# A change to a kernel

A Trainium2 kernel in Tile. Each change is traced through the code before it is run; then its result is given, and at the end why.

## The inputs

From the reference program:

~~~python
D_MODEL = 1024
BATCH = 1
SEQ = 512
DEPTH = 2
GRID_W = 64
CTX_LEN = 256
HEAD_DIM = 64
MIX_WIDTH = D_MODEL
A_HEADS = MIX_WIDTH // (2 * HEAD_DIM)
A_WIDTH = A_HEADS * HEAD_DIM
DECAY_LORA = 64
ICLR_LORA = 64
GATE_LORA = 128
B_HEADS = MIX_WIDTH // (2 * HEAD_DIM)
B_KV_HEADS = 2
WINDOW = 128
BLOCK = 128
C_HEADS = MIX_WIDTH // (2 * HEAD_DIM)
NA_KH = 8
NA_KW = 16
NA_QC = 16
NA_KC = 32
D_HEADS = MIX_WIDTH // (2 * HEAD_DIM)
D_KV_HEADS = 2
D_FF = 4 * D_MODEL
ROPE_BASE = 10000.0
NORM_EPS = 1e-6
GN_EPS = 64e-5
NEG_INF = -1e30
ATTN_SCALE = HEAD_DIM ** -0.5
N_EVEN = (DEPTH + 1) // 2
N_ODD = DEPTH // 2
A_IN = 3 * A_WIDTH + 2 * DECAY_LORA + 2 * ICLR_LORA + GATE_LORA
B_IN = (B_HEADS + 2 * B_KV_HEADS) * HEAD_DIM
C_IN = 3 * C_HEADS * HEAD_DIM
D_IN = (D_HEADS + 2 * D_KV_HEADS) * HEAD_DIM
EVEN_IN = A_IN + B_IN
ODD_IN = C_IN + D_IN
kernel_name = "hybrid_rwkv7_window_natten_gqa_diffusion_trunk"
~~~

The reference program's inputs, by name, type and shape:

~~~text
x: float32 [1, 512, 1024]
c: float32 [1, 1024]
ctx: float32 [1, 256, 1024]
c_ctx: float32 [1024]
w_ada: float32 [2, 1024, 6144]
b_ada: float32 [2, 6144]
g_pre_mix: float32 [2, 1024]
g_post_mix: float32 [2, 1024]
g_pre_ff: float32 [2, 1024]
g_post_ff: float32 [2, 1024]
w_in_even: float32 [1, 1024, 2688]
w_in_odd: float32 [1, 1024, 2304]
w_out: float32 [2, 1024, 1024]
w_ff1: float32 [2, 1024, 4096]
w_ff2: float32 [2, 4096, 1024]
a_mu_prev: float32 [1, 1920]
a_mu_next: float32 [1, 1920]
a_w0: float32 [1, 2, 512]
a_w2: float32 [1, 2, 64, 512]
a_a0: float32 [1, 2, 512]
a_a2: float32 [1, 2, 64, 512]
a_g2: float32 [1, 128, 512]
a_k_k: float32 [1, 512]
a_k_a: float32 [1, 512]
a_r_k: float32 [1, 8, 64]
a_gn_w: float32 [1, 512]
a_gn_b: float32 [1, 512]
b_sink: float32 [1, 8]
c_rpb: float32 [1, 8, 15, 31]
d_q_gain: float32 [1, 64]
d_k_gain: float32 [1, 64]
~~~

## The kernel

This version passes the check below. Parts that the changes do not touch are left out, as marked.

~~~python
import itertools
import math
from contextlib import ExitStack, contextmanager
import numpy as np
import concourse.bass as bass
import concourse.tile as tile
from concourse import bass_utils, mybir
from concourse._compat import with_exitstack
F32 = mybir.dt.float32
F32R = mybir.dt.float32r
AF = mybir.ActivationFunctionType
ALU = mybir.AluOpType
AX = mybir.AxisListType
PSUM = bass.MemoryType.PSUM
DRAM = bass.MemoryType.DRAM
D = 1024
KT = 8
L = 512
CTX = 256
T = L + CTX
# ... lines 21 to 29 stand in the diff
C0 = 6
ORDERED = {mybir.EngineType.PE, mybir.EngineType.Activation, mybir.EngineType.DVE, mybir.EngineType.SP}
NP = 8
NCH = 12
FWD = [8, 9, 10, 11] + list(range(8))
BWD = [11, 10, 9, 8] + list(range(7, -1, -1))
VEC = {}
_n = 0
for _name, _w in [("c", 8), ("cc", 8), ("bada0", 48), ("bada1", 48), ("gpm", 16), ("gqm", 16), ("gpf", 16), ("gqf", 16),
                  ("mup", 15), ("mun", 15), ("w0", 8), ("a0", 8), ("kk", 4), ("ka", 4), ("rk", 4), ("gnw", 4),
                  ("gnb", 4), ("qg", 1), ("kg", 1), ("sink", 8)]:
    VEC[_name] = slice(_n, _n + _w)
    _n += _w
# ... lines 43 to 50 stand in the diff
def constants():
    con = np.zeros((128, NCON), np.float32)
    p = np.arange(128)
    con[:, CON["ident"]] = np.eye(128)
    blk = (p[:, None] // 64 == p[None, :] // 64).astype(np.float32)
    con[:, CON["bones"]] = blk
    con[:, CON["cent"]] = np.eye(128) - blk / 64.0
    con[:, CON["ones"]] = 1.0
    con[:, CON["bo2"]] = (p[:, None] // 64 == np.arange(2)[None]).astype(np.float32)
    s = p[:, None] % 64
# ... lines 61 to 67 stand in the diff
    col = (tok % 64).astype(np.float32)[None] * inv[:, None]
    ang = np.concatenate([row, col, row, col], 0)
    sgn = np.concatenate([-np.ones(32), np.ones(32)]).astype(np.float32)[:, None]
    rot = np.stack([np.tile(np.cos(ang), (2, 1)), np.tile(np.sin(ang) * sgn, (2, 1))], 1).astype(np.float32)
    j = np.arange(128)[None]
    q = p[:, None]
# ... lines 74 to 79 stand in the diff
        ws = np.clip(qc - 8, 0, 48)[:, None]
        kc = min(max(16 * m - 8, 0), 32) + np.arange(256)[None] % 32
        nm[:, i] = np.where((kc >= ws) & (kc < ws + 16), 0.0, NEG)[:, ::-1]
    return con, nm, rot
A_COL = [1536, 1664, 1792] + [b + 128 * p for p in range(4) for b in (0, 512, 1024)]
E_COL = A_COL + [1920 + 128 * j for j in range(4)] + [2432, 2560]
O_COL = [2048, 2176] + [1536 + 128 * j for j in range(4)] + [512 + 128 * j for j in range(4)] + \
        [1024 + 128 * j for j in range(4)] + [128 * j for j in range(4)]
ROT = np.concatenate([np.arange(16), 32 + np.arange(16), 16 + np.arange(16), 48 + np.arange(16)])
E_ROT = [1920 + 128 * j for j in range(4)] + [2432]
O_ROT = [2048] + [1536 + 128 * j for j in range(4)]
def layout(i):
# ... lines 92 to 94 left out
    def mt(w, cols, rot=()):
        w = w.reshape(KT, 128, -1)
        r2 = np.concatenate([ROT, 64 + ROT])
# ... lines 98 to 104 left out
    for l in range(2):
        put(f"bada{l}", fm(f["b_ada"][l]))
# ... lines 107 to 123 left out
    con, nm, rot = constants()
# ... lines 125 to 144 left out
def trunk(ctx: ExitStack, tc: tile.TileContext, xT, cT, vec_d, wada, we, wo_in, wout, wf1, wf2, lw2_d, la2_d, lg2_d,
          rpb_d, con_d, nm_d, rot_d, out):
    nc = tc.nc
    V, S, G, PE = nc.vector, nc.scalar, nc.gpsimd, nc.tensor
    tt, ts, stt = V.tensor_tensor, V.tensor_scalar, V.scalar_tensor_tensor
    def act(o, i, f=AF.Copy, **k):
        return S.activation(o, i, f, **k)
    def pool(name, bufs=1, **k):
        return tc.tile_pool(name=name, bufs=bufs, reuse_waits="tile", **k)
    cp = ctx.enter_context(pool("cp"))
    sp = ctx.enter_context(pool("sp", 4))
    dp = ctx.enter_context(pool("dp", space=DRAM))
    con = cp.tile([128, CON["tri"].start], F32, name="con")
# ... lines 158 to 160 left out
    C = {k: con[:, s] for k, s in CON.items() if k != "tri"}
    VV = {k: vec[:, s] for k, s in VEC.items()}
    ident = C["ident"]
    PS = [None, None, None]
    @contextmanager
    def psum(n1, n2, n3=0):
        with ExitStack() as es:
            for q, n in enumerate((n1, n2, n3)):
                PS[q] = PS[q] if q == 2 else None
                if n:
                    PS[q] = es.enter_context(pool(f"ps{q}", n, space=PSUM))
            yield
# ... lines 173 to 176 left out
    def wide():
        return PS[1].tile([128, 1024], F32, name="b2")
    def aux():
        return PS[2].tile([128, 512], F32, name="ax")
    def split(o_hi, o_lo, x, eng=V):
        act(o_hi, x)
        eng.tensor_tensor(o_lo, x, o_hi.bitcast(F32), op=ALU.subtract)
    class Stream:
        def __init__(self, wp, srcs, raws, n, cols=None):
            self.wp, self.srcs, self.raws, self.n = wp, srcs, raws, n
            self.raw, self.got, self.taken = [], [], 0
        def load(self):
            while len(self.raw) < len(self.srcs) and len(self.raw) < len(self.got) + self.raws:
                t = self.wp.tile([128, KT, 128], F32, name="w_raw", bufs=self.raws)
                src = self.srcs[len(self.raw)]
                nc.sync.dma_start(t if len(src.shape) == 3 else t.rearrange("p a b -> p (a b)"), src)
                self.raw.append(t)
        def ahead(self, n, more=True, eng=V):
            while len(self.got) < min(len(self.srcs), self.taken + n):
                if more or len(self.raw) == len(self.got):
                    self.load()
                hi = self.wp.tile([128, KT, 128], F32R, name="w_hi", bufs=self.n)
                lo = self.wp.tile([128, KT, 128], F32R, name="w_lo", bufs=self.n)
                split(hi, lo, self.raw[len(self.got)], eng)
                self.raw[len(self.got)] = None
                self.got.append((hi, lo))
            if more:
                self.load()
# ... lines 205 to 212 left out
        G.tensor_tensor(dst, src, C["mhalf"][:, :n], op=ALU.pow)
# ... lines 214 to 229 left out
    def square_sum(pl, h, sq, nb=1):
# ... lines 231 to 243 left out
    def residual(pl, l, sub, c, o, acc, h, store, nxt=None):
        n = h.shape[2]
        res = []
# ... lines 247 to 253 left out
        if nxt:
# ... lines 255 to 258 left out
            yield from rstd_bcast(acc, n, res)
            yield from modulated(pl, h, res[1], n, l, sub, c, uh, ul, tok)
    si = cp.tile([128, KT, 32], F32, name="si")
    V.memset(si, 0.0)
# ... lines 263 to 266 left out
    tt(si.rearrange("p k c -> p c k")[:, 0:2], th.rearrange("p (c k) -> p c k", c=2), cc.rearrange("p (c k) -> p c k", c=2), op=ALU.mult)
    mod = cp.tile([128, 2, 48, 2], F32, name="mod")
    def ada(wa, n, mk, which, eng):
        todo = [wada[l, q, kp] for l, q in which for kp in range(4)]
        got = []
        def load():
            if todo:
                w = wa.tile([128, 2, 512], F32, name="w_raw")
                eng.dma_start(w, todo.pop(0))
                got.append(w)
        for _ in range(n - 1):
            load()
        yield
        for l, q in which:
            ps = mk()
            for kp in range(4):
                w = got.pop(0)
                for k in range(2):
                    for j in range(4):
                        PE.matmul(ps[32 * j:32 * j + 32, 0:128], si[:, 2 * kp + k, :], w[:, k, j * 128:(j + 1) * 128],
                                  start=kp + k == 0, stop=kp == 3 and k == 1)
                yield
                load()
            rows = sp.tile([128, 128], F32, name="adar", bufs=2)
            act(rows, ps[:, 0:128])
            yield
            pt = ps[:, 256:264]
            PE.matmul(pt, rows, C["sel"], start=True, stop=True)
# ... lines 295 to 300 stand in the diff
    def mods(l, sub, which, ks=slice(0, KT)):
        m = mod[:, l].rearrange("p (s k) c -> p s k c", s=6)
        pre, post = (("gpm", "gqm"), ("gpf", "gqf"))[sub]
        for c in range(2):
            if which == "pre":
                V.tensor_copy(sh[:, l, sub, c, ks], m[:, 3 * sub, ks, c])
                stt(gg[:, l, sub, c, ks], m[:, 3 * sub + 1, ks, c], 1.0, VV[pre][:, l * 8:l * 8 + 8][:, ks], op0=ALU.add, op1=ALU.mult)
            else:
                tt(go[:, l, sub, c], m[:, 3 * sub + 2, :, c], VV[post][:, l * 8:l * 8 + 8], op=ALU.mult)
# ... lines 310 to 312 left out
    scr = dp.tile([21, 128, T], F32, name="scr")
    hsc = dp.tile([128, KT, T], F32, name="hsc")
    mixd = dp.tile([KT, 128, T], F32, name="mixd")
# ... lines 316 to 319 left out
    tt(om, VV["mup"], VV["mun"], op=ALU.add)
    ts(om, om, -1.0, 1.0, op0=ALU.mult, op1=ALU.add)
    def heads_rstd(pl, x, n, ops, out, name="t0", bufs=2, slow=0, **k):
# ... lines 323 to 325 left out
        for _ in range(slow):
            yield
        pc = one()
        for t in range(nt):
            PE.matmul(pc[:, 2 * t:2 * t + 2], sq[:, t * 128:(t + 1) * 128], C["bo2"], start=True, stop=True)
        n12 = sp.tile([128, 12], F32, name="n12")
        ops(n12[:, :2 * nt], pc[:, 0:2 * nt])
        r12 = sp.tile([128, 12], F32, name="r12")
        pow_mhalf(r12[:, :2 * nt], n12[:, :2 * nt], 2 * nt)
        for _ in range(1 + slow):
            yield
        rx = pl.tile([128, 12, 64], F32, name=name, bufs=bufs)
        V.tensor_copy(rx[:, :2 * nt, :], r12[:, :2 * nt].unsqueeze(2).to_broadcast([128, 2 * nt, 64]))
        for _ in range(slow):
# ... lines 340 to 348 left out
    def product(w, uh, ul, a, b, step=8):
        hi, lo = w
        ps = one()
# ... lines 352 to 357 left out
    def columns(W, ms, uh, ul, done, parts=lambda m: ((0, L), (L, T))):
# ... lines 359 to 393 left out
    def vtok(pl, vfm, nt=6):
        v = pl.tile([128, nt, 128], F32, name="v")
        pt = wide()
# ... lines 397 to 412 left out
    def soft_t(P, n, PT, mk):
        h = (n + 1) // 2 if n > 4 else n
        for k0, k1 in ((0, h), (h, n)):
            if k1 > k0:
                pt = mk()
# ... lines 418 to 420 left out
    def attend(pl, items, mk, nmax):
# ... lines 422 to 427 left out
        def values():
            (_, _, _, n, v, put), pts, rs = vals
            po = mk()
            for k in range(n):
                for h in range(2):
                    PE.matmul(po[h * 64:h * 64 + 64, 0:128], v(h, k), pts[h][:, k], start=k == 0, stop=k == n - 1)
            PE.transpose(po[:, 128:256], rs.rearrange("p h v -> p (h v)"), ident)
            rb = pl.tile([128, 128], F32, name="rb")
            act(rb, po[:, 128:256])
            put(po[:, 0:128], rb)
        def advance(it):
            nonlocal soft, vals
            new = ([], sp.tile([128, 2], F32, name="sm")) if it else None
# ... lines 441 to 453 left out
            if it:
# ... lines 455 to 457 left out
                new = (new[0], rs)
# ... lines 459 to 498 left out
    def units_b(bt):
        env = {}
        def unit(jp):
            if jp == 0:
                env["rot"] = rot_table(bt)
                env["tri"] = bt.tile([128, 256], F32, name="tri")
# ... lines 505 to 522 left out
            gs = slice(g * 64, g * 64 + 64)
# ... lines 524 to 564 left out
    def units_d(dt, scr, out):
        env = {}
        def unit(jp):
# ... lines 568 to 589 left out
            gs = slice(g * 64, g * 64 + 64)
# ... lines 591 to 618 left out
    def units_c(ct, nm, need, begun, mk, out):
        def unit(pr):
# ... lines 621 to 646 left out
            pt = wide()
# ... lines 648 to 651 left out
            pt = mk()
# ... lines 653 to 677 left out
    def ffstream(wp, l):
        srcs = [wout[l, m] for m in range(KT)]
        for b in range(8):
            srcs += [w[l, 4 * b + j] for w in (wf1, wf2) for j in range(4)]
        return Stream(wp, srcs + ([wo_in[m] for m in range(6)] if l == 0 else []), 2, 8)
# ... lines 683 to 708 left out
        return dict(lw2=lw2, la2=la2, scan=scan, w0h=w0h, kkh=kkh, kah=kah, oka=oka, ldc=ldc, E=E, wl=wl, al=al)
# ... lines 710 to 721 left out
    def prep(p, R, rt, iv, sts, res):
# ... lines 723 to 735 left out
        E, EI, IC = R["E"], [], []
        for d in range(2):
# ... lines 738 to 753 left out
            IC.append(lora(R["la2"], R["al"], R["w0h"][:, 8 + d * 4 + p:8 + d * 4 + p + 1], rt.tile([128, T], F32, name=f"ic{d}")))
# ... lines 755 to 761 left out
        XI = st.tile([128, NCH, 2, 64], F32, name="XI")
        xv = XI.rearrange("p c h t -> p (c h) t")
        wc = st.tile([128, 2, NCH + 1], F32, name="wc")
        AR = st.tile([128, NCH, 4, 64], F32, name="ar")
        BK = [st.tile([128, NCH, 128], F32, name=f"bk{d}") for d in range(2)]
        side = lambda d: (slice(0, 64), slice(64, 128))[::1 - 2 * d]
        rev = lambda a, d: a[:, :, ::-1] if d else a
        PARTS = (((slice(0, 4), slice(8, 12)), (slice(4, 12), slice(0, 8))), ((slice(None, None, -1), slice(0, 12)),))
        for d in range(2):
# ... lines 771 to 777 left out
            tt(rev(bk[:, :, side(d)[0]], d), c3(be), c3(EI[d]), op=ALU.mult)
            yield
        for s0 in (0, 4, 8):
            pg = wide().rearrange("p (h c t) -> p h c t", h=2, t=64)
            for c in range(4):
                for d in range(2):
                    for h in range(2):
                        hs = slice(h * 64, h * 64 + 64)
                        PE.matmul(pg[d * 64:d * 64 + 64, h, c, :], BK[d][hs, (FWD, BWD)[d][s0 + c], side(d)[0]], AR[hs, s0 + c, d, :], start=True, stop=True)
            tt(XI[:, s0:s0 + 4].rearrange("p c h t -> p h c t"), pg[:, :, 0:4],
               C["mab"].unsqueeze(1).unsqueeze(1).to_broadcast([128, 2, 4, 64]), op=ALU.mult)
            yield
        for d in range(2):
            for b in range(2):
                o = d * 64 + b * 32
                i0 = d * 48 + b * 24
                nc.sync.dma_start(nscr[p, i0:i0 + 24].rearrange("i s t -> s i t"), xv[o:o + 32, :, 32 * b:32 * b + 32])
        N = iv.tile([128, 32, 32], F32, name="N")
        nc.sync.dma_start(N[0:96], nscr[p])
        X = iv.tile([128, 32, 32], F32, name="X")
        G.memset(X[0:96], 0.0)
        G.memset(X[0:96].rearrange("p a b -> p (a b)")[:, 0::33], 1.0)
        for d in range(2):
            for st_, ch in PARTS[d]:
                act(wc[:, d, 1:][:, st_], E[d][:, ch, 1 if d else 64])
            act(IC[d], IC[d], AF.Identity, scale=R["kah"][:, p:p + 1], bias=R["oka"][:, p:p + 1])
            yield QUIET
        kds = st.tile([128, T], F32, name="kds")
        for d in range(2):
            kd = tmp() if d else kds
            G.tensor_tensor(kd, IC[d], k, op=ALU.mult)
            yield QUIET
            tt(rev(BK[d][:, :, side(d)[1]], d), c3(kd), c3(EI[d]), op=ALU.mult)
            yield QUIET
            for st_, ch in PARTS[d]:
                tt(AR[:, st_, 2 + d], c3(r)[:, ch], E[d][:, ch, 1:65], op=ALU.mult)
# ... lines 814 to 819 stand in the diff
            pr = iv.tile([128, 256], F32, name="pr")
            tv = pr[0:96, 0:a * b].rearrange("p (i t) -> p i t", t=b)
            tt(tv, X[0:96, 0:a, s:s + 1].to_broadcast([96, a, b]), N[0:96, s:s + 1, s + 1:32].to_broadcast([96, a, b]), op=ALU.mult)
            tt(X[0:96, 0:a, s + 1:32], X[0:96, 0:a, s + 1:32], tv, op=ALU.add)
            if s % 2:
                yield QUIET if s > QS else None
        V.tensor_copy(N[0:96].rearrange("p s i -> p i s"), X[0:96])
        nc.sync.dma_start(xscr[p], X[0:96])
        nc.sync.dma_start(tscr[p], N[0:96])
        w1 = rt.tile([128, T], F32, name="xw")
        for d in range(2):
            for b in range(2):
                o = d * 64 + b * 32
# ... lines 833 to 839 stand in the diff
            for i in range(12):
                for o in (0, 64):
                    PE.matmul(pw[o + 32:o + 64, i * 32:i * 32 + 32], xv[o:o + 32, 12 * q + i, 32:64], w1[o:o + 32, (12 * q + i) * 32:(12 * q + i) * 32 + 32], start=True, stop=True)
            for o in (0, 64):
                act(w1[o + 32:o + 64, q * 384:q * 384 + 384], pw[o + 32:o + 64, 0:384])
            yield
        for q in range(2):
            pw = one()
            for i in range(12):
                for o in (0, 64):
                    PE.matmul(pw[o:o + 32, i * 32:i * 32 + 32], w1[o + 32:o + 64, (12 * q + i) * 32:(12 * q + i) * 32 + 32], xv[o + 32:o + 64, 12 * q + i, 32:64], start=True, stop=True)
            for o in (0, 64):
# ... lines 852 to 894 stand in the diff
                    PE.matmul(pa[half(1 - d), h, i], BK[d][half(h), ch[d][NB * b + i], half(1 - d)], AR[half(h), NB * b + i, d], start=True, stop=True)
            tt(AK, pa, C["mab"].unsqueeze(1).unsqueeze(1).to_broadcast([128, 2, NB, 64]), op=ALU.mult)
            pr = wide().rearrange("p (h x) -> p h x", h=2)[:, :, 0:NB * 128].rearrange("p h (x t) -> p h x t", t=64)
            for d in range(2):
                for i in range(NB):
# ... lines 900 to 915 stand in the diff
                    PE.matmul(pu[half(d), i, h], XI[half(d), NB * b + i, h], XA[half(d), i, h], start=True, stop=True)
# ... lines 917 to 979 stand in the diff
        nc.sync.dma_start(v, scr[3 + 3 * p + 2])
        yv = y.rearrange("p c (h f) -> p (c h) f", h=2)
        yf = y.rearrange("p c f -> p (c f)")
        sq = ct.tile([128, T], F32, name="t", bufs=2)
        act(sq, yf, AF.Square)
        pb = wide()
        for a, b in ((0, L), (L, T)):
            PE.matmul(pb[:, a:b], C["bones"], kds[:, a:b], start=True, stop=True)
        yield
        n12 = sp.tile([128, 12], F32, name="n12")
        V.tensor_reduce(n12, sq.rearrange("p (c f) -> p c f", f=64), axis=AX.X, op=ALU.add)
        ts(n12, n12, 1.0 / 64, 64e-5, op0=ALU.mult, op1=ALU.add)
        r12 = sp.tile([128, 12], F32, name="r12")
        pow_mhalf(r12, n12, 12)
        yield
        bv = v
        tt(bv, pb[:, :T], v, op=ALU.mult)
        yield
        tt(yv, yv, r12.unsqueeze(2).to_broadcast([128, 12, 64]), op=ALU.mult)
        yield
        pt = wide()
        for j in range(6):
            PE.transpose(pt[:, j * 128:(j + 1) * 128], y[:, j, :], ident)
        stt(bv, pt[:, :T], VV["gnw"][:, p:p + 1], bv, op0=ALU.mult, op1=ALU.add)
        yield
        pg = wide()
        for a, b in ((0, L), (L, T)):
            PE.matmul(pg[:, a:b], gate[0][:, p * 128:(p + 1) * 128], gate[1][:, a:b], start=True, stop=True)
        stt(bv, bv, VV["gnb"][:, p:p + 1], pg[:, :T], op0=ALU.add, op1=ALU.mult)
        nc.scalar.dma_start(mixd[p], bv)
        yield
    def bonus(p, ct, res, gate, dst):
        kds = res[p][4]
        v = ct.tile([128, T], F32, name="t", bufs=2)
        nc.sync.dma_start(v, scr[3 + 3 * p + 2])
        pb = wide()
        for a, b in ((0, L), (L, T)):
            PE.matmul(pb[:, a:b], C["bones"], kds[:, a:b], start=True, stop=True)
        tt(dst, pb[:, :T], v, op=ALU.mult)
        yield
        pg = wide()
        for a, b in ((0, L), (L, T)):
            PE.matmul(pg[:, a:b], gate[0][:, p * 128:(p + 1) * 128], gate[1][:, a:b], start=True, stop=True)
        g = ct.tile([128, T], F32, name="g")
        act(g, pg[:, :T])
        p3w["gate"] = g
        yield
    def mix_last(p, y, ct, dst, g, mk):
# ... lines 1028 to 1034 left out
        for a, b in ((0, 256), (256, T)):
# ... lines 1036 to 1038 left out
            pt = mk()
# ... lines 1040 to 1044 left out
    def drain(*gs, fill=lambda: None):
        gs = list(gs)
# ... lines 1047 to 1051 left out
    mixs = [ExitStack() for _ in range(4)]
    res = {}
    p3w = {}
    preps = {}
    sts = [mixs[0].enter_context(pool("st0")), None]
    def until(g, mark):
        for t in g:
            if t == mark:
                return
            yield t
    def front(p):
        if p < 4:
            preps[p] = prep(p, R, rt, iv, sts, res)
            yield from until(preps[p], FRONT)
# ... lines 1066 to 1069 left out
    early = None
    with psum(2, 2), pool("pat", 2, space=PSUM) as pat, pool("wp", side="right") as wp, pool("ub", 1, side="right") as ub:
        uh, ul = utiles(ub)
        ms = [19, 20, 15, 16, 17, 18] + list(range(15))
        W = Stream(wp, [we[m] for m in ms], 2, 3)
# ... lines 1075 to 1115 left out
        with tc.manual_schedule(engines=ORDERED):
# ... lines 1117 to 1123 left out
            ad = {q: ada(wa0, 5, one, [(0, q)], nc.sync) for q in (0, 2, 1, 3)}
# ... lines 1125 to 1187 left out
        R = mix_setup(mixs[1].enter_context(pool("rc")))
        btx = ExitStack()
        with pool("po", 1, side="right") as pp:
            bt = btx.enter_context(pool("bt", 1, side="right"))
            cur = {}
            def done(m, a, b, ps):
# ... lines 1194 to 1202 left out
                if b == T:
                    nc.scalar.dma_start(scr[m], o)
            for n, m in enumerate(ms[:3]):
                done(m, 0, L, first_ps[n])
            for n, m in enumerate(ms[:3]):
                ps = one()
                some(ps, ws[n], L, T, 0, KT)
                W.ahead(min(n + 1, 2))
                done(m, L, T, ps)
            cg = columns(W, ms[3:], uh, ul, done)
            for _ in range(C0):
                next(cg)
            mk = lambda: pat.tile([128, 512], F32, name="ax")
            ab = attend(bt, units(units_b(bt), 1), mk, 5)
            n, due = 24, 0.0
            while next(cg, "end") != "end":
                n += 1
                due += RATE1 if ab else RATE2
                while due >= 1:
                    due -= 1
                    if ab and next(ab, "end") == "end":
                        ab = None
                        btx.close()
                        rt, iv = (mixs[q].enter_context(pool(("rt", "iv")[q - 2])) for q in (2, 3))
                    if ab is None and n > 6 * 12 + 3:
                        if early is None:
                            mix_lora(R)
                            early = first()
                        next(early, None)
            if ab:
                drain(ab)
                btx.close()
                rt, iv = (mixs[q].enter_context(pool(("rt", "iv")[q - 2])) for q in (2, 3))
            if early is None:
                mix_lora(R)
                early = first()
    p3w.update(x=ctx.enter_context(ExitStack()), m=ctx.enter_context(ExitStack()))
# ... lines 1240 to 1325 stand in the diff
        for _ in end:
            pass
    for l in range(2):
        for sub in range(2):
            for w in ("pre", "post"):
                if (l, sub, w) != (0, 0, "pre"):
                    mods(l, sub, w)
    GROUPS = [(0, slice(0, 256)), (0, slice(256, 512)), (1, slice(512, 768))]
    pend = []
    def tick():
        if pend and next(pend[0], pend) is pend:
            pend.pop(0)
    def flush():
        while pend:
            tick()
    def out_ff(l, W, ub, nxt, om=None):
# ... lines 1342 to 1345 left out
        def matmuls(o, pairs):
            step = 12 if o.shape[-1] <= 256 else 6
            for n, (a, b) in enumerate(pairs):
                PE.matmul(o, a, b, start=n == 0, stop=n == len(pairs) - 1)
                if n % step == step - 1:
                    tick()
        own = ExitStack()
# ... lines 1353 to 1361 left out
        with pool("op", 1, side="right") as op:
            mx = ExitStack()
            mp = mx.enter_context(pool("mp", 1, side="right"))
            def mixed(gi):
                if not l and gi == 0:
                    return p3w["mh"]
                own = mp if l or gi == 1 else p3w["m0"]
                mh = own.tile([128, KT, 256], F32R, name="mh", bufs=1 + l)
                ml = own.tile([128, KT, 256], F32R, name="ml", bufs=1 + l)
                for k in (4, 0):
                    n = 4
                    if om is None:
                        n = 4 if k else 3
                        mr = p3w["m0"].tile([128, 4, 256], F32, name="mr")[:, :n]
                        nc.sync.dma_start(mr, mixd[k:k + n, :, groups[gi][1]].rearrange("k p t -> p k t"))
                    else:
                        mr = om[:, k:k + 4, groups[gi][1]]
# ... lines 1379 to 1384 left out
            for gi, (c, tok) in enumerate(groups):
                mh, ml = nm
# ... lines 1387 to 1496 left out
    with ExitStack() as p3:
        W = p3w["W"]
# ... lines 1499 to 1532 left out
    with ExitStack() as p5:
        atx, dtx, colx, pss = (p5.enter_context(ExitStack()) for _ in range(4))
        om1 = p5.enter_context(pool("om1")).tile([128, KT, L], F32, name="om")
        at = atx.enter_context(pool("at", 1))
# ... lines 1537 to 1570 left out
        begun = 0
        def step():
            nonlocal W5
            if cgs and 4 - len(cgs) < begun + 2 and next(cgs[0], "end") == "end":
                cgs.pop(0)
                if not cgs:
                    colx.close()
                    ubx.close()
                    wp5 = p5.enter_context(pool("wp5", side="right"))
                    W5 = ffstream(wp5, 1)
        for _ in range(6):
# ... lines 1582 to 1586 left out
        def started(pr):
            nonlocal begun
            begun = pr + 1
# ... lines 1590 to 1597 left out
        for _ in attend(at, items(), aux, 6):
# ... lines 1599 to 1609 left out
        for _ in out_ff(1, W5, ub, None, om1):
            pass
def kernel(**inputs):
# ... lines 1613 to 1615 left out
    arrays, args = {}, []
    for name in NAMES:
        a = np.ascontiguousarray(arrs[name])
        arrays[f"in_{name}_dram"] = a
        args.append(nc.dram_tensor(f"in_{name}_dram", a.shape, mybir.dt.from_np(a.dtype), kind="ExternalInput").ap())
# ... lines 1621 to 1626 left out
~~~

## The check

Each version is built for the chip and then run in the instruction-level simulator with its race detector on. The run must end, and the outputs must be finite and agree with the reference within bounds. A version can fail by a data race, a semaphore race, a deadlock, NaN or inf, wrong values, a read of memory that it has not written, or a refusal by the build. The simulator fills memory that was never written with NaN and refuses most reads of bytes that still belong to an earlier tile. Tile gives a tile its slot at its first write; tiles of one tag take their slots in the order in which the code first writes them, while other ready work may be reordered; a deadlock over slots is found when the kernel is built.

## Change 1, to the kernel above

~~~diff
--- before.py
+++ after.py
@@ -21,9 +21,11 @@
 NFF = 32
 NEG = -1.0e30
 EM05 = math.exp(-0.5)
-RATE1, RATE2, RATE3, RATE4, RATE5 = 2.0, 1.5, 1.3, 0.6, 0.5
+RATE1, RATE2, RATE3 = 2.0, 1.5, 1.4
 QUIET = "quiet"
 FRONT = "front"
+SIDE = "side"
+TURN = "turn"
 READY = "ready"
 MERGE = "merge"
 QS = 21
@@ -43,8 +45,8 @@
 NVEC = _n
 CON = {}
 _n = 0
-for _name, _w in [("ident", 128), ("bones", 128), ("cent", 128), ("ones", 1), ("bo2", 2), ("mab", 64), ("mr", 384), ("i2", 64),
-                  ("mhalf", 12), ("sel", 8), ("tri", 256)]:
+for _name, _w in [("ident", 128), ("bones", 128), ("cent", 128), ("ones", 1), ("bo2", 2), ("mab", 64), ("mr", 128), ("i2", 64),
+                  ("mhalf", 12), ("sel", 8), ("sel4", 4), ("tri", 256)]:
     CON[_name] = slice(_n, _n + _w)
     _n += _w
 NCON = _n
@@ -61,7 +63,7 @@
     t = np.arange(64)[None]
     con[:, CON["mab"]] = s < t
     con[:, CON["i2"]] = s == t
-    con[:, CON["mr"]] = np.concatenate([np.tile(s <= t, (1, 3)), np.tile(s + t <= 63, (1, 3))], 1)
+    con[:, CON["mr"]] = np.concatenate([s <= t, s + t <= 63], 1)
     inv = (np.float32(10000.0) ** (-np.arange(16, dtype=np.float32) / np.float32(16))).astype(np.float32)
     tok = np.arange(L)
     row = (tok // 64).astype(np.float32)[None] * inv[:, None]
@@ -74,6 +76,7 @@
     con[:, CON["tri"]] = np.concatenate([np.where(j >= q, 0.0, NEG), np.where(j <= q, 0.0, NEG)], 1)
     con[:, CON["mhalf"]] = -0.5
     con[:, CON["sel"]] = (p[:, None] // 32 == np.arange(8)[None] // 2) & (p[:, None] % 32 == np.arange(8)[None] % 2)
+    con[:, CON["sel4"]] = con[:, CON["sel"]][:, 0:4] + con[:, CON["sel"]][:, 4:8]
     nm = np.zeros((128, 3, 256), np.float32)
     for i, m in enumerate((0, 1, 3)):
         qc = 16 * m + p % 16
@@ -295,6 +298,41 @@
             bb = VV[f"bada{l}"][:, 4 * q:4 * q + 4]
             tt(mod[:, l, 4 * q:4 * q + 4, :], pt.rearrange("p (a b) -> p a b", b=2),
                bb.unsqueeze(2).to_broadcast([128, 4, 2]), op=ALU.add)
+    class Ada:
+        def __init__(self, wa, which, eng):
+            self.wa, self.eng, self.got, self.rows = wa, eng, [], []
+            self.which = [(l, q, h) for l, q in which for h in range(2)]
+            self.todo = [wada[l, q, kp][:, :, 256 * h:256 * h + 256] for l, q, h in self.which for kp in range(4)]
+        def load(self, n):
+            while self.todo and len(self.got) < n:
+                w = self.wa.tile([128, 2, 256], F32, name="w_half")
+                self.eng.dma_start(w, self.todo.pop(0))
+                self.got.append(w)
+        def run(self, n):
+            if not self.which:
+                return
+            ps = wide()[:, 0:128]
+            for kp in range(4):
+                w = self.got.pop(0)
+                for k in range(2):
+                    for j in range(2):
+                        b = 32 * (2 * k + j)
+                        PE.matmul(ps[b:b + 32], si[:, 2 * kp + k, :], w[:, k, j * 128:(j + 1) * 128], start=kp == 0, stop=kp == 3)
+            self.load(n)
+            rows = sp.tile([128, 128], F32, name="adar", bufs=2)
+            act(rows, ps)
+            self.rows.append((rows, self.which.pop(0)))
+        def turn(self):
+            if not self.rows:
+                return
+            pt = wide()
+            for n, (rows, _) in enumerate(self.rows):
+                PE.matmul(pt[:, 4 * n:4 * n + 4], rows, C["sel4"], start=True, stop=True)
+            for n, (_, (l, q, h)) in enumerate(self.rows):
+                m = slice(4 * q + 2 * h, 4 * q + 2 * h + 2)
+                tt(mod[:, l, m, :], pt[:, 4 * n:4 * n + 4].rearrange("p (a b) -> p a b", b=2),
+                   VV[f"bada{l}"][:, m].unsqueeze(2).to_broadcast([128, 2, 2]), op=ALU.add)
+            self.rows = []
     gg = cp.tile([128, 2, 2, 2, KT], F32, name="gg")
     go = cp.tile([128, 2, 2, 2, KT], F32, name="go")
     sh = cp.tile([128, 2, 2, 2, KT], F32, name="sh")
@@ -814,6 +852,7 @@
             yield QUIET
         G.tensor_tensor(kds, kds, kd, op=ALU.add)
         stt(kds, kds, VV["rk"][:, p:p + 1], r, op0=ALU.mult, op1=ALU.mult)
+        res[p] = (AR, BK, XI, wc, kds)
         yield READY
         for s in range(31):
             a, b = s + 1, 31 - s
@@ -833,7 +872,6 @@
                 i0 = d * 48 + b * 24
                 nc.sync.dma_start(xv[o:o + 32, :, 32 * b:32 * b + 32], xscr[p, i0:i0 + 24].rearrange("i s t -> s i t"))
             nc.sync.dma_start(w1[d * 64:d * 64 + 32].rearrange("s (i t) -> s i t", t=32), tscr[p, d * 48:d * 48 + 24].rearrange("i s t -> s i t"))
-        res[p] = (AR, BK, XI, wc, kds)
         yield MERGE
         for q in range(2):
             pw = one()
@@ -852,43 +890,59 @@
                 act(xv[o:o + 32, 12 * q:12 * q + 12, 32:64], pw[o:o + 32, 0:384].rearrange("p (i t) -> p i t", t=32))
             yield
     NB = 3
-    def chunks(p, y, ct, pch, res):
-        AR, BK, XI, wc, kds = res[p]
+    WH = 6
+    def batches(y, ct, pch, res, done_y):
         half = lambda q: slice(q * 64, q * 64 + 64)
         HD = [(h, d) for h in range(2) for d in range(2)]
         ch = (FWD, BWD)
-        v = ct.tile([128, T], F32, name="v")
-        nc.sync.dma_start(v, scr[3 + 3 * p + 2])
-        py = pch.tile([128, 2, 512], F32, name="py")
-        pd = pch.tile([128, 128], F32, name="pd")
-        yp = py[:, :, 0:384].rearrange("p h (c f) -> p h c f", f=64)
-        B = [{} for _ in range(NCH // NB)]
-        def factors(b):
+        nb = NCH // NB
+        B = [{} for _ in range(4 * nb)]
+        tiles = {}
+        def tile_of(g):
+            p = g // nb
+            if p not in tiles:
+                tiles[p] = dict(X=None)
+            return tiles[p]
+        def values_in(p):
+            v = ct.tile([128, T], F32, name="v")
+            nc.sync.dma_start(v, scr[3 + 3 * p + 2])
+            tile_of(p * nb)["v"] = v
+        def factors(g):
+            p, b = divmod(g, nb)
+            AR, BK, XI, wc, kds = res[p]
             pt = wide()[:, 0:NB * 256].rearrange("p (x h k) -> p h x k", x=2 * NB, h=2)
-            BT = B[b]["BT"] = ct.tile([128, 2, 2 * NB, 128], F32, name="BT", bufs=2)
+            BT = B[g]["BT"] = ct.tile([128, 2, 2 * NB, 128], F32, name="BT", bufs=2)
             for d in range(2):
                 for i in range(NB):
                     PE.transpose(pt[:, :, d * NB + i], BK[d][:, ch[d][NB * b + i], :], ident)
             act(BT[:, :, :, 0:64], pt)
-            XA = B[b]["XA"] = ct.tile([128, NB, 2, 128], F32, name="XA", bufs=2)
-            pw = wide()
+            XA = B[g]["XA"] = ct.tile([128, NB, 2, 128], F32, name="XA", bufs=2)
+            pw = B[g]["pw"] = wide()
             pt = pw[:, 0:NB * 128].rearrange("p (i h k) -> p i h k", i=NB, h=2)
             for i in range(NB):
                 PE.transpose(pt[:, i], AR[:, NB * b + i, 0:2].rearrange("p d t -> p (d t)"), ident)
-            pv = pw[:, 512:512 + NB * 128].rearrange("p (i f) -> p i f", i=NB)
-            vr = ct.tile([128, NB, 64], F32, name="vr", bufs=2)
+            act(XA[:, :, :, 64:128], pt)
+            v = tile_of(g)["v"]
+            vr = B[g]["vr"] = ct.tile([128, NB, 64], F32, name="vr", bufs=2)
             c0 = BWD[NB * b + NB - 1]
             act(vr[:, ::-1, ::-1], c3(v)[:, c0:c0 + NB])
+        def values(g):
+            p, b = divmod(g, nb)
+            v, vr, pw = tile_of(g)["v"], B[g]["vr"], B[g]["pw"]
+            pv = pw[:, 512:512 + NB * 128].rearrange("p (i f) -> p i f", i=NB)
             for i in range(NB):
                 for d in range(2):
                     c = FWD[NB * b + i]
                     PE.matmul(pv[half(1 - d), i], vr[:, i] if d else v[:, c * 64:c * 64 + 64], C["cent"], start=True, stop=True)
-            act(XA[:, :, :, 64:128], pt)
-            Z = B[b]["Z"] = ct.tile([128, NB, 2, 2, 64], F32, name="Z", bufs=2)
+            Z = B[g]["Z"] = ct.tile([128, NB, 2, 2, 64], F32, name="Z", bufs=2)
             for d in range(2):
                 act(Z[half(1 - d), :, d].rearrange("p i h v -> p i (h v)"), pv[half(1 - d)])
-        def masked(b):
-            AK = B[b]["AK"] = ct.tile([128, 2, NB, 64], F32, name="AK")
+            if b == nb - 1 and p < 3:
+                values_in(p + 1)
+        def masked(g):
+            p, b = divmod(g, nb)
+            AR, BK, XI, wc, kds = res[p]
+            AK = B[g]["AK"] = ct.tile([128, 2, NB, 64], F32, name="AK")
             pa = wide().rearrange("p (h x) -> p h x", h=2)[:, :, 0:NB * 64].rearrange("p h (i t) -> p h i t", i=NB)
             for i in range(NB):
                 for h, d in HD:
@@ -900,16 +954,20 @@
                     for j in range(2):
                         for h in range(2):
                             PE.matmul(pr[half(j), h, d * NB + i], BK[d][half(h), ch[d][NB * b + i], half(j)], AR[half(h), NB * b + i, 2 + d], start=True, stop=True)
-            tt(B[b]["BT"][:, :, :, 64:128], pr, C["mr"].rearrange("p (x t) -> p x t", t=64).unsqueeze(1).to_broadcast([128, 2, 2 * NB, 64]), op=ALU.mult)
-        def own(b):
-            AK, Z, XA = (B[b][x] for x in ("AK", "Z", "XA"))
+            for d in range(2):
+                x = slice(d * NB, d * NB + NB)
+                tt(B[g]["BT"][:, :, x, 64:128], pr[:, :, x], C["mr"][:, 64 * d:64 * d + 64].unsqueeze(1).unsqueeze(1).to_broadcast([128, 2, NB, 64]), op=ALU.mult)
+        def own(g):
+            AK, Z, XA = (B[g][x] for x in ("AK", "Z", "XA"))
             px = wide()[:, 0:NB * 128].rearrange("p (i h v) -> p i h v", i=NB, h=2)
             for i in range(NB):
                 for h, d in HD:
                     PE.matmul(px[half(d), i, h], AK[half(1 - d), h, i], Z[half(1 - d), i, d, h], start=True, stop=True)
             act(XA[:, :, :, 0:64], px)
-        def solved(b):
-            Z, XA = B[b]["Z"], B[b]["XA"]
+        def solved(g):
+            p, b = divmod(g, nb)
+            XI = res[p][2]
+            Z, XA = B[g]["Z"], B[g]["XA"]
             pu = wide()[:, 0:NB * 256].rearrange("p (i h x) -> p i h x", i=NB, h=2)
             for i in range(NB):
                 for h, d in HD:
@@ -917,63 +975,83 @@
             act(XA[:, :, :, 64:128], pu[:, :, :, 64:128])
             for d in range(2):
                 act(Z[half(d), :, d], pu[half(d), :, :, 0:64])
-        def gained(b):
-            BT, Z = B[b]["BT"], B[b]["Z"]
+        def gained(g):
+            BT, Z = B[g]["BT"], B[g]["Z"]
             pn = wide()[:, 0:NB * 128].rearrange("p (i d v) -> p i d v", i=NB, d=2)
             for i in range(NB):
                 for d in range(2):
                     for h in range(2):
                         PE.matmul(pn[half(h), i, d], BT[:, h, d * NB + i, 0:64], Z[:, i, d, h], start=True, stop=True)
-            N = B[b]["N"] = ct.tile([128, NB, 2, 64], F32, name="Nb", bufs=2)
+            N = B[g]["N"] = ct.tile([128, NB, 2, 64], F32, name="Nb", bufs=2)
             act(N, pn)
-        def given(b, h):
-            BT, Z = B[b]["BT"], B[b]["Z"]
+        def given(g):
+            BT, Z = B[g]["BT"], B[g]["Z"]
+            b = g % nb
+            if not b:
+                py = pch.tile([128, 2, 512], F32, name="py")
+                tile_of(g)["y"] = py[:, :, 0:384].rearrange("p h (c f) -> p h c f", f=64)
+            yp = tile_of(g)["y"]
             for i in range(NB):
-                for d in range(2):
-                    c = ch[d][NB * b + i]
-                    PE.matmul(yp[half(c % 2), h, c // 2], BT[:, h, d * NB + i, 64:128], Z[:, i, d, h], start=not b and not i, stop=False)
-        def passed(b):
-            BT, XA = B[b]["BT"], B[b]["XA"]
+                for h in range(2):
+                    for d in range(2):
+                        c = ch[d][NB * b + i]
+                        PE.matmul(yp[half(c % 2), h, c // 2], BT[:, h, d * NB + i, 64:128], Z[:, i, d, h], start=not b and not i, stop=False)
+        def begun(g):
+            p, b = divmod(g, nb)
+            AR = res[p][0]
             i0 = 0 if b else 1
             pm = wide().rearrange("p (d x) -> p d x", d=2)[:, :, 0:NB * 128].rearrange("p d (i k) -> p d i k", i=NB)
             for d in range(2):
                 PE.matmul(pm[:, d, i0:, 0:64], ident, C["i2"].unsqueeze(1).to_broadcast([128, NB - i0, 64]), start=True, stop=False)
                 PE.matmul(pm[:, d, i0:, 64:128], ident, AR[:, NB * b + i0:NB * b + NB, 2 + d], start=False, stop=False)
+            B[g]["pm"] = pm
+        def passed(g):
+            p, b = divmod(g, nb)
+            wc = res[p][3]
+            BT, XA, pm = B[g]["BT"], B[g]["XA"], B[g]["pm"]
+            i0 = 0 if b else 1
             for i in range(i0, NB):
                 for h, d in HD:
                     PE.matmul(pm[half(h), d, i], XA[half(d), i, h, 64:128], BT[half(d), h, d * NB + i], start=False, stop=i == NB - 1)
-            MQ = B[b]["MQ"] = ct.tile([128, 2, NB, 128], F32, name="MQ", bufs=2)
+            MQ = B[g]["MQ"] = ct.tile([128, 2, NB, 128], F32, name="MQ", bufs=2)
             tt(MQ[:, :, i0:], pm[:, :, i0:], wc[:, :, NB * b + i0:NB * b + NB].unsqueeze(3).to_broadcast([128, 2, NB - i0, 128]), op=ALU.mult)
-        X = None
-        def step(b, i):
-            nonlocal X
+        def step(g, i):
+            b = g % nb
             s = NB * b + i
-            N = B[b]["N"][:, i]
+            t = tile_of(g)
+            N, St = B[g]["N"][:, i], t["X"]
             if not s:
-                X = N
+                t["X"] = N
                 return
-            MQ, St = B[b]["MQ"], X
+            MQ, yp = B[g]["MQ"], t["y"]
             if s < NCH - 1:
+                pd = wide()[:, 0:128]
                 for d in range(2):
                     for h in range(2):
                         PE.matmul(pd[half(h), half(d)], MQ[half(h), d, i, 0:64], St[half(h), d], start=True, stop=True)
-                X = ct.tile([128, 2, 64], F32, name="x", bufs=2)
+                X = t["X"] = ct.tile([128, 2, 64], F32, name="x", bufs=2)
                 tt(X, pd.rearrange("p (d v) -> p d v", d=2), N, op=ALU.add)
             for d in range(2):
                 c = ch[d][s]
                 for h in range(2):
                     PE.matmul(yp[half(c % 2), h, c // 2], MQ[half(h), d, i, 64:128], St[half(h), d], start=False, stop=s == NCH - 1)
-        nb = NCH // NB
-        for b in range(nb + 1):
-            new, old = b < nb, b > 0
-            work = [new and (factors, b), old and (gained, b - 1), old and (passed, b - 1), new and (masked, b),
-                    old and (step, b - 1, 0), old and (given, b - 1, 0), new and (own, b), old and (given, b - 1, 1),
-                    old and (step, b - 1, 1), new and (solved, b), old and (step, b - 1, 2)]
-            for f, *args in filter(None, work):
-                f(*args)
-                yield
-        act(y.rearrange("p c (h f) -> p h c f", h=2), yp)
-        yield
+            if s == NCH - 1:
+                act(y.rearrange("p c (h f) -> p h c f", h=2), yp)
+                done_y.append(g // nb)
+        values_in(0)
+        for g in range(-1, 4 * nb + 1):
+            old, now, new = 0 < g, 0 <= g < 4 * nb, g + 1 < 4 * nb
+            work = [old and (given, g - 1), new and (factors, g + 1), now and (begun, g), TURN, new and (values, g + 1), now and (gained, g),
+                    new and (masked, g + 1), now and (passed, g), SIDE, new and (own, g + 1),
+                    old and (step, g - 1, 1), SIDE, old and (step, g - 1, 2), new and (solved, g + 1), now and (step, g, 0)]
+            for w in filter(None, work):
+                if w in (SIDE, TURN):
+                    yield w
+                    continue
+                if w[0] is solved and not w[1] % nb:
+                    yield MERGE
+                w[0](*w[1:])
+                yield (w[0].__name__, w[1])
     def mix_out(p, y, gate, ct, res):
         kds = res[p][4]
         v = ct.tile([128, T], F32, name="t", bufs=2)
@@ -1240,86 +1318,89 @@
     with ExitStack() as p2:
         def side(name, n=1):
             return p2.enter_context(pool(name, n, side="right"))
-        sts[1], ct, tl, wa = side("st1"), side("ct"), side("tl"), side("wa", 3)
-        p2.enter_context(psum(0, 2))
+        sts[1], ct, tl, wa = side("st1"), side("ct"), side("tl"), side("wa", WH)
+        p2.enter_context(psum(0, 3))
         pch = p2.enter_context(pool("pch", 1, space=PSUM))
-        pad = p2.enter_context(pool("pad", 1, space=PSUM))
-        mk = lambda: pad.tile([128, 512], F32, name="ad")
-        ag = ada(wa, 3, mk, [(0, q) for q in range(4, 12)] + [(1, q) for q in range(12)], nc.sync)
+        ag = Ada(wa, [(0, q) for q in range(4, 12)] + [(1, q) for q in range(12)], nc.sync)
+        ag.load(WH)
         y = tl.tile([128, 6, 128], F32, name="y")
-        for t in early:
-            if t != QUIET:
-                next(ag, None)
+        for n, t in enumerate(early):
+            if t != QUIET and n % 4 == 0:
+                ag.turn()
+                ag.run(WH)
         gate = mix_gate(tl)
+        def turns(*gs):
+            gs = list(gs)
+            while gs:
+                for g in list(gs):
+                    t = next(g, gs)
+                    if t is gs:
+                        gs.remove(g)
+                    else:
+                        yield t
+        def behind(p):
+            def out():
+                if p:
+                    while p - 1 not in done_y:
+                        yield QUIET
+                    yield from mix_out(p - 1, y, gate, tl, res)
+            if p < 3:
+                if p:
+                    yield from until(preps[p + 1], READY)
+                yield from turns(until(preps[p + 1], MERGE), out(), front(p + 2))
+                yield from preps[p + 1]
+                return
+            yield from out()
+            for x in mixs[::-1]:
+                x.close()
+            p3w["W"] = ffstream(p3w["x"].enter_context(pool("wp3")), 0)
+            m0 = p3w["m0"] = p3w["m"].enter_context(pool("m0"))
+            p3w["last"] = m0.tile([128, T], F32, name="last")
+            yield from bonus(3, tl, res, gate, p3w["last"])
+            mh = m0.tile([128, KT, 256], F32R, name="mh")
+            ml = m0.tile([128, KT, 256], F32R, name="ml")
+            p3w["mh"] = mh, ml
+            for j in range(8):
+                for _ in range(3):
+                    yield
+                p3w["W"].ahead(j + 1)
+                if j in (5, 6):
+                    a, b = ((4, 8), (0, 3))[j - 5]
+                    if a:
+                        mr = m0.tile([128, 4, 256], F32, name="mr")
+                    else:
+                        mr = tl.tile([128, T], F32, name="t", bufs=2).rearrange("p (k t) -> p k t", k=3)
+                    nc.sync.dma_start(mr, mixd[a:b, :, 0:256].rearrange("k p t -> p k t"))
+                    split(mh[:, a:b], ml[:, a:b], mr)
+        p2.enter_context(tc.manual_schedule(engines={mybir.EngineType.PE, mybir.EngineType.SP}))
         for t in until(preps[1], READY):
-            next(ag, None)
+            pass
         for t in preps[0]:
-            next(ag, None)
-        p2.enter_context(tc.manual_schedule(engines={mybir.EngineType.PE}))
-        for p in range(4):
-            cg, n = chunks(p, y, ct, pch, res), 0
-            def turns(*gs):
-                gs = list(gs)
-                while gs:
-                    for g in list(gs):
-                        t = next(g, gs)
-                        if t is gs:
-                            gs.remove(g)
-                        else:
-                            yield t
-            def behind():
-                def out():
-                    return mix_out(p - 1, y, gate, tl, res) if p else iter(())
-                if p < 3:
-                    yield from turns(until(preps[p + 1], MERGE), out(), front(p + 2))
-                else:
-                    yield from out()
-                    for x in mixs[::-1]:
-                        x.close()
-                    p3w["W"] = ffstream(p3w["x"].enter_context(pool("wp3")), 0)
-                    m0 = p3w["m0"] = p3w["m"].enter_context(pool("m0"))
-                    p3w["last"] = m0.tile([128, T], F32, name="last")
-                    yield from bonus(3, tl, res, gate, p3w["last"])
-                    mh = m0.tile([128, KT, 256], F32R, name="mh")
-                    ml = m0.tile([128, KT, 256], F32R, name="ml")
-                    p3w["mh"] = mh, ml
-                    for j in range(8):
-                        for _ in range(3):
-                            yield
-                        p3w["W"].ahead(j + 1)
-                        if j in (5, 6):
-                            a, b = ((4, 8), (0, 3))[j - 5]
-                            if a:
-                                mr = m0.tile([128, 4, 256], F32, name="mr")
-                            else:
-                                mr = tl.tile([128, T], F32, name="t", bufs=2).rearrange("p (k t) -> p k t", k=3)
-                            nc.sync.dma_start(mr, mixd[a:b, :, 0:256].rearrange("k p t -> p k t"))
-                            split(mh[:, a:b], ml[:, a:b], mr)
-            bg = behind()
-            due = [0.0, 0.0]
-            t = None
-            for _ in cg:
-                n += 1
-                due[0] += RATE3
-                due[1] += RATE4
-                while due[0] >= 1:
-                    due[0] -= 1
-                    next(bg, None)
-                while due[1] >= 1:
-                    due[1] -= 1
-                    next(ag, None)
-            def rest():
-                if p < 2:
-                    yield from until(preps[p + 2], READY)
-                if p < 3:
-                    yield from preps[p + 1]
-            for t in itertools.chain(bg, rest()):
-                due[1] += RATE5
-                while due[1] >= 1:
-                    due[1] -= 1
-                    next(ag, None)
-        for _ in ag:
             pass
+        done_y = []
+        bgs = [behind(p) for p in range(4)]
+        due, p = 0.0, 0
+        for t in batches(y, ct, pch, res, done_y):
+            if t == SIDE:
+                ag.run(WH)
+            elif t == TURN:
+                ag.turn()
+            elif t == MERGE:
+                if p:
+                    for _ in bgs[p - 1]:
+                        pass
+                p += 1
+            elif p:
+                due += RATE3
+                while due >= 1:
+                    due -= 1
+                    next(bgs[p - 1], None)
+        for _ in bgs[3]:
+            pass
+        while ag.which or ag.rows:
+            ag.run(WH)
+            ag.turn()
+        mk = wide
         end = mix_last(3, y, tl, p3w["last"], p3w["gate"], mk)
         next(end)
         split(*(m[:, 3] for m in p3w["mh"]), p3w["last"][:, 0:256])
~~~

### Trace

1. Hunks in order.
- Constants: RATE3 is 1.4, RATE4 and RATE5 go, SIDE and TURN arrive.
- `mr` shrinks from 384 to 128 columns and `sel4` of 4 columns is added.
- Class `Ada`: tags `w_half`, `adar`, and PSUM from `wide()`.
- `prep`: `res[p]` is set before READY.
- `chunks` becomes `batches`, one pipeline over 16 batches; `pd` moves to `wide()`, and `pw` and `pm` are kept across steps.
- Phase two: `psum(0, 3)`, `pad` gone, `wa` with 6 slots, PE and SP ordered from `until(preps[1], READY)` on, `behind` rewritten.

2. PSUM space. `wide` is [128,1024] F32, two banks; three make 6. `py` is [128,2,512], two banks. 6 + 2 = 8, the whole PSUM; before it was 4 + 2 + 1 + 1. SBUF: `wa` was 3 × 4096 bytes and is 6 × 2048, equal. `con` loses 256 columns and gains 4. No growth.

3. Does Ada compute the same numbers? Output rows sit at `b = 32 * (2 * k + j)`, so each k has its own quadrant, and `start=kp == 0` clears only that bank and quadrant, as the Trainium skill gives for a first matmul. `sel4` column n picks p//32 equal to n//2 or n//2+2, and p%32 equal to n%2, so it sums k=0 and k=1 for chunk j=n//2, batch n%2. The target `4*q + 2*h + j` matches columns 256h+128j of the weight. All 128 partitions of `ps` are written. Correct.

4. Ada slots. `load(6)` gives 6 halves and `run` pops 4, then refills. `adar` has 2 slots: each trip has two SIDEs and then the next trip's TURN. At the end, the g=16 SIDEs may leave two rows, and the tail calls `run` before `turn`, making three. The third `act(rows, ps)` waits for row 0's release, by the matmul on row 0; `turn` emits row 0's matmul before row 2's, so PE reaches it. The loop `while ag.which or ag.rows` finishes the list before `mods`.

5. The mask. `C["mr"]` is now [s<=t, s+t<=63]. Each d multiplies `pr[:, :, x]` by 64 columns broadcast to [128,2,3,64]. Old x 0..2 had the first pattern and 3..5 the second. Same values; one PSUM input.

6. Batch tiles, middle trip g=5. `given(4)` reads BT(4), Z(4). Then `factors(6)` writes BT and XA, two slots with 5 and 6 alive; XA(4) was last read by `passed(4)`. `values(6)` takes Z(4)'s slot after `given(4)`. `gained(5)` takes the Nb slot of 3, last read in trip 4. `passed(5)` takes the MQ slot of 3, also finished in trip 4. `AK` is consumed by `own` in the same trip. No slot waits on a later PE instruction here.

7. First and last trips. g=-1 runs factors, values, masked, own, solved of 0; `values_in(0)` comes first. `values(3)` at g=2 loads v for p=1, after v of p=0 has its last readers. g=16 runs `given(15)` and steps 1 and 2, so s=11 is met for p=3.

8. `py` has one slot. Step s=11 of p=0 is `step(3,2)` in trip 4 and copies to `y`; `given(4)` makes the new `py` in trip 5. Within p, `given` at b=0, i=0 has `start` for both halves of both banks before any `step` writes: `step(0,0)` returns at `if not s`. Later writes overwrite where the bit is clear and add where set. Sound.

9. Is `y` overwritten before `mix_out` reads it? `mix_out(0)` starts after trip 4 and is drained by the MERGE of trip 7; the next copy is in trip 8. For p=2, done in trip 12, bgs[3] gets about 50 advances before trip 16, and `mix_out` has under a dozen yields. The gate `p - 1 not in done_y` is always satisfied before a drain.

10. Could `wide` deadlock? `pw` lives from `factors` to `values`, `pm` from `begun` to `passed`: two held, one free for TURN's `pt`, `gained`, `masked`, and the background. `mix_out`'s `pb` lives over yields, but its reader is on VectorE, unordered, and needs only `v`, whose DMA was issued earlier. So the third slot comes back. Whether the left-out part of `prep` ever holds two at once is not shown.

11. `res` and READY. `factors(4)` at g=3 needs `res[1]`, set before READY; AR and BK are complete there. `solved(4)` needs the merged XI, and MERGE drains bgs[0], ending `preps[1]`. `factors(8)` comes after some 50 advances, enough for READY of prep 2.

12. st0 reuse: prep 2 writes AR, BK, XI, wc after trip 3's MERGE. `begun(3)`, `passed(3)` and `solved(3)` are already emitted; what remains of p=0 in `batches` reads BT, Z, MQ, N and x. `kds` differs: `mix_out(0)` reads the old one later, so prep 2's kds write waits for that matmul. Before READY nothing on PE follows kds. After READY `front(3)` shares rt tiles, and its DMAs could wait for prep 2's kds. Advances up to `done_y`: about 11 yields × 1.4 ≈ 15, against at least 13 for READY; at most a first step of `front(3)` is emitted. Even then `pb`'s matmul needs no later SP item, and Ada's next run has its weights issued earlier. No cycle.

13. SP is now ordered. Prep 1's `nc.sync.dma_start(N[0:96], nscr[p])` waits for prep 0's N, released after `nc.sync.dma_start(tscr[p], N[0:96])`. If prep 0 stood at READY, that store would come later on SP and lock. `first()` is left out; the old steady order (MERGE of one, READY of the next, then the rest) suits prep 0 at MERGE, with the store already emitted. In the later trips prep 1 is fully emitted before prep 2 passes FRONT. Open only through unseen lines.

14. Closing `mixs` in bgs[3] follows `mix_out(2)`, the last reader of st0's kds; p=3 lives in st1. `mk = wide` serves `mix_last` with a larger tile.

15. Weighing: no printed line yields a fault. The riskiest new access is the SP order around prep 0's N, then `wide` held twice; both would be a deadlock. For what is printed, `pw` and `pm` leave a slot, and `given` placed first frees BT and Z. Forecast: the version should pass, with deadlock the main alternative.

Verdict before the run: it passes the check (chance of passing: 71 in 100).

### Result

The version passed the check. It also gave the right result on a Trainium2 chip.

## Why change 1 passed

A near version deadlocked:

~~~text
DeadlockException: Deadlock detected!
Tile X_5242 (needed by I-5243, InstMemset from kernel.py::836) is waiting for a slot of tag 'X' (without tag= or offset=, a tile's tag is its name) of pool 'iv' (bufs=1); all of that tag's slots are held by X_3659.
Tile BT_4188 (needed by I-4195, InstActivation from kernel.py::154) is waiting for a slot of tag 'BT' (without tag= or offset=, a tile's tag is its name) of pool 'ct' (bufs=2); all of that tag's slots are held by BT_3789, BT_3949.
[cut]
~~~

From that version to this one:

~~~diff
--- before.py
+++ after.py
@@ -955,6 +955,7 @@
                         for h in range(2):
                             PE.matmul(pr[half(j), h, d * NB + i], BK[d][half(h), ch[d][NB * b + i], half(j)], AR[half(h), NB * b + i, 2 + d], start=True, stop=True)
-            di = lambda a: a.rearrange("p h (d i) t -> p h d i t", d=2)
-            tt(di(B[g]["BT"][:, :, :, 64:128]), di(pr), C["mr"].rearrange("p (d t) -> p d t", d=2).unsqueeze(1).unsqueeze(3).to_broadcast([128, 2, 2, NB, 64]), op=ALU.mult)
+            for d in range(2):
+                x = slice(d * NB, d * NB + NB)
+                tt(B[g]["BT"][:, :, x, 64:128], pr[:, :, x], C["mr"][:, 64 * d:64 * d + 64].unsqueeze(1).unsqueeze(1).to_broadcast([128, 2, NB, 64]), op=ALU.mult)
         def own(g):
             AK, Z, XA = (B[g][x] for x in ("AK", "Z", "XA"))
@@ -1041,6 +1042,6 @@
         for g in range(-1, 4 * nb + 1):
             old, now, new = 0 < g, 0 <= g < 4 * nb, g + 1 < 4 * nb
-            work = [new and (factors, g + 1), now and (begun, g), TURN, new and (values, g + 1), now and (gained, g),
-                    old and (given, g - 1), new and (masked, g + 1), now and (passed, g), SIDE, new and (own, g + 1),
+            work = [old and (given, g - 1), new and (factors, g + 1), now and (begun, g), TURN, new and (values, g + 1), now and (gained, g),
+                    new and (masked, g + 1), now and (passed, g), SIDE, new and (own, g + 1),
                     old and (step, g - 1, 1), SIDE, old and (step, g - 1, 2), new and (solved, g + 1), now and (step, g, 0)]
             for w in filter(None, work):
~~~

The easiest place to break was the two-slot tag `BT`. `factors(g + 1)` writes a new `BT` while those of g and g-1 may still be live, and the last reader of batch g-1's tile is `given(g - 1)`. PE follows code order under `manual_schedule`, and the transposes of `factors` and the matmuls that depend on its result are queued on PE. In this version `old and (given, g - 1)` is the first item of `work`, so the older of the two holders is released by PE instructions that precede everything needing the new tile.

In the near version `factors(g + 1)` came first and `given(g - 1)` stood after `begun`, `values` and `gained`. Its message says `BT_4188`, needed by an `InstActivation`, waits while `BT_3789, BT_3949` hold both slots: the third `BT` against two live ones. The only activation that writes a `BT` is `act(BT[:, :, :, 0:64], pt)`. With `pt` unread, its `wide()` slot stays taken, and `pw` and `pm` hold the other two slots of `psum(0, 3)`. `pm` is held until `passed`, and `values` cannot free `pw`, because its new `Z` also waits for `given(g - 1)`. The next `wide()` user on PE, at the latest `gained(g)`, cannot start, so `given`, which stands behind it on PE, is never reached. The message is cut, so the wait on `wide()` is read from the printed code. The `X` of pool `iv` is the other reported wait; its place in the cycle is not printed. The diff's other hunk splits one mask multiplication on VectorE into two that give the same values, and it takes no slot. The rule comes from the message and the code's order.

The trace in hindsight. Step 6 decided it: `given(4)` read BT(4) before `factors(6)` took its slot; step 15 repeats that `given` placed first frees BT and Z. The last sentence of step 6, "No slot waits on a later PE instruction here", states the condition that the near version broke.

The count in step 9, "`mix_out` has under a dozen yields", holds: the printed `mix_out` has six. Steps 10, 12 and 13 rested on left-out lines of `prep` and `first()`. The pass settles that neither `wide` nor the SP order around `N` locks in this build.

To carry over. When a software pipeline keeps tiles of a two-slot tag alive across trips on an ordered engine, check that the old tile's last reader is issued before the work that depends on the new tile's first write.
